# A change to a kernel

A Trainium2 kernel in Tile for eight cores. Each change is traced through the code before it is run; then its result is given, and at the end why.

## The inputs

From the reference program:

~~~python
D_MODEL = 2048
BATCH = 1
SEQ = 256
DEPTH = 1
ATTN_WIDTH = D_MODEL // 2
CONV_WIDTH = D_MODEL - ATTN_WIDTH
HEAD_DIM = 128
N_HEADS = ATTN_WIDTH // HEAD_DIM
IN_COLS = 3 * ATTN_WIDTH + 2 * CONV_WIDTH
BLOCK = 256
TOP_BLOCKS = 3
Q_CHUNK = 16
CONV_K = 31
N_BUCKETS = 32
MAX_DISTANCE = 128
N_GROUPS = 4
EXPERTS_PER_GROUP = 8
N_EXPERTS = N_GROUPS * EXPERTS_PER_GROUP
EXPERT_TOP_K = 2
D_EXPERT = 256
PLE_DIM = 256
ALPHA = (2 * DEPTH) ** 0.25
BETA = (8 * DEPTH) ** -0.25
LN_EPS = 1e-5
kernel_name = "hymba_moba_conformer_hmoe_deepnorm"
_drawn_inputs = setup_float32
def setup_float32(seed: int = 0) -> dict:
    key = jax.random.key(0)
    ks = jax.random.split(key, 24)
    f32 = jnp.float32
    nrm = lambda k, shape, s: jax.random.normal(k, shape, f32) * s
    return {
        "x": nrm(ks[0], (BATCH, SEQ, D_MODEL), 1.0),
        "p": nrm(ks[1], (DEPTH, BATCH, SEQ, PLE_DIM), 1.0),
        "w_in": nrm(ks[2], (DEPTH, D_MODEL, IN_COLS), D_MODEL ** -0.5),
        "conv_w": nrm(ks[3], (DEPTH, CONV_K, CONV_WIDTH), CONV_K ** -0.5),
        "conv_b": nrm(ks[4], (DEPTH, CONV_WIDTH), 0.02),
        "conv_ln_g": 1.0 + nrm(ks[5], (DEPTH, CONV_WIDTH), 0.02),
        "conv_ln_b": nrm(ks[6], (DEPTH, CONV_WIDTH), 0.02),
        "w_out": nrm(ks[7], (DEPTH, ATTN_WIDTH + CONV_WIDTH, D_MODEL), BETA * D_MODEL ** -0.5),
        "rel_bias": nrm(ks[8], (N_BUCKETS, N_HEADS), 0.5),
        "ln1_g": 1.0 + nrm(ks[9], (DEPTH, D_MODEL), 0.02),
        "ln1_b": nrm(ks[10], (DEPTH, D_MODEL), 0.02),
        "router_g_w": nrm(ks[11], (DEPTH, D_MODEL, N_GROUPS), D_MODEL ** -0.5),
        "router_g_b": nrm(ks[12], (DEPTH, N_GROUPS), 0.01),
        "router_e_w": nrm(ks[13], (DEPTH, D_MODEL, N_EXPERTS), D_MODEL ** -0.5),
        "router_e_b": nrm(ks[14], (DEPTH, N_EXPERTS), 0.01),
        "expert_w_gu": nrm(ks[15], (DEPTH, N_EXPERTS, D_MODEL, 2 * D_EXPERT), D_MODEL ** -0.5),
        "expert_w_down": nrm(ks[16], (DEPTH, N_EXPERTS, D_EXPERT, D_MODEL), BETA * D_EXPERT ** -0.5),
        "ln2_g": 1.0 + nrm(ks[17], (DEPTH, D_MODEL), 0.02),
        "ln2_b": nrm(ks[18], (DEPTH, D_MODEL), 0.02),
        "ple_w": nrm(ks[19], (DEPTH, PLE_DIM, D_MODEL), 0.5 * PLE_DIM ** -0.5),
        "ple_gate_w": nrm(ks[20], (DEPTH, D_MODEL, D_MODEL), D_MODEL ** -0.5),
    }
def setup_float32(seed=0):
    import zlib
    import numpy as np
    out = dict(_drawn_inputs(seed))
    spreads = {}
    factors = {'conv_b': 3.532,
     'conv_ln_g': 6.003,
     'conv_ln_b': 5.896,
     'router_g_b': 6.491,
     'router_e_b': 5.383,
     'ln2_g': 2.909,
     'ln2_b': 2.928}
    for name, (base, spread) in spreads.items():
        noise = np.random.default_rng([zlib.crc32(name.encode()), seed]).standard_normal(out[name].shape)
        drawn = base * np.exp(spread * noise) if base else spread * noise
        out[name] = __import__('jax').numpy.asarray(drawn.astype(out[name].dtype))
    for name, factor in factors.items():
        out[name] = (out[name] * factor).astype(out[name].dtype)
    return out
def setup_inputs():
    return {k: jnp.asarray(v).astype(jnp.bfloat16) for k, v in setup_float32(0).items()}
~~~

## The kernel

This version passes the check below.

~~~python
import math
import numpy as np
from concourse import mybir
import concourse.bass as bass
BF = mybir.dt.bfloat16
F32 = mybir.dt.float32
I32 = mybir.dt.int32
ALU = mybir.AluOpType
ACT = mybir.ActivationFunctionType
AX = mybir.AxisListType.X
MESH = ("core_a", "core_b", "hbm")
GROUPS = [list(range(8))]
ALPHA = 2.0 ** 0.25
EPS = 1e-5
NEG = -1e30
CAP = 64
def input_shard_spec():
    return {
        "conv_w": (None, None, MESH),
        "conv_b": (None, MESH),
        "conv_ln_g": (None, MESH),
        "conv_ln_b": (None, MESH),
        "rel_bias": (None, MESH),
        "expert_w_gu": (None, MESH, None, None),
        "expert_w_down": (None, MESH, None, None),
        "ple_w": (None, None, MESH),
        "ple_gate_w": (None, None, MESH),
    }
def _bucket_onehot():
    n_b, max_d = 32, 128
    x = np.arange(384)
    r = 255 - x
    n = np.maximum(r, 0)
    half = n_b // 2
    nf = np.maximum(n, half).astype(np.float32)
    large = half + (np.log(nf / np.float32(half)) / np.float32(math.log(max_d / half)) * np.float32(n_b - half)).astype(np.int32)
    large = np.minimum(large, n_b - 1)
    b = np.where(n < half, n, large)
    oh = np.zeros((33, 384), np.float32)
    for i in range(384):
        if r[i] >= 0:
            oh[b[i], i] = 1.0
        else:
            oh[32, i] = 1.0
    return oh
def kernel(tc, ins, outs):
    nc = tc.nc
    V, S, T, G = nc.vector, nc.scalar, nc.tensor, nc.gpsimd
    onehot_dram = nc.inline_tensor(_bucket_onehot(), name="bucket_onehot")
    sync_dep = mybir.DependencyInfo(mybir.DependencyClass.Sync, mybir.DependencyReason.DATA)
    def send(cc, k, out, in_, **pattern):
        inc = cc.remote_dma_broadcast_einops(out, in_, remote_sem=cc.sems[k], **pattern)
        cc.wait_inc(cc.sems[k], inc, acquire=[out])
    with (
        tc.sbuf_pool(name="w", bufs=1) as wp,
        tc.sbuf_pool(name="c", bufs=1) as cp,
        tc.sbuf_pool(name="a", bufs=1) as ap,
        tc.sbuf_pool(name="t", bufs=4) as tp_,
        tc.sbuf_pool(name="b", bufs=5) as bp,
        tc.psum_pool(name="ps_mm", bufs=4) as pmm,
        tc.psum_pool(name="ps_sm", bufs=1) as psm,
        tc.psum_pool(name="ps_wm", bufs=1) as pwm,
        tc.psum_pool(name="ps_tp", bufs=2) as ptp,
    ):
        pid = nc.sync.partition_id()
        def rstd_of(mean, msq, n, nm):
            v = ap.tile([128, n], F32, name=nm + "_v")
            V.tensor_tensor(v[:], mean, mean, op=ALU.mult)
            V.tensor_tensor(v[:], msq, v[:], op=ALU.subtract)
            V.tensor_scalar(v[:], v[:], 0.0, EPS, op0=ALU.max, op1=ALU.add)
            r = ap.tile([128, n], F32, name=nm + "_r")
            G.tensor_tensor(r[:], v[:], nhalf[:, 0:n], op=ALU.pow)
            return r
        wsrc = cp.tile([128, 512], BF, name="wsrc")
        V.memset(wsrc[:], 0.0)
        wps_ = pwm.tile([128, 512], F32, name="wm")
        def keep_clock(n, after=None, w=512):
            if after is None:
                for _ in range(n):
                    T.matmul(wps_[:, 0:w], wsrc[:, 0:128], wsrc[:, 0:w], start=True, stop=True)
            else:
                with tc.issue_after(after.ins):
                    for _ in range(n):
                        T.matmul(wps_[:, 0:w], wsrc[:, 0:128], wsrc[:, 0:w], start=True, stop=True)
        diag = bp.tile([128, 31, 128], BF, name="diag", tag="big")
        x = bp.tile([128, 2, 2048], BF, name="x", tag="big")
        paced = []
        def stream(out, in_, depth=3):
            d = nc.sync.dma_start(out=out, in_=in_)
            if len(paced) >= depth:
                tc.add_manual_dep(d.ins, paced[-depth].ins.name, sync_dep, reason="pace the weight stream")
            paced.append(d)
            return d
        relb = cp.tile([33, 1], BF, name="relb")
        V.memset(relb[:], NEG)
        S.dma_start(out=relb[0:32, :], in_=ins["rel_bias"][:, :])
        oh_f = cp.tile([33, 384], F32, name="oh_f")
        S.dma_start(out=oh_f[:], in_=onehot_dram[:])
        cstk = cp.tile([34, 128], BF, name="cstk")
        S.dma_start(out=cstk[0:31, :], in_=ins["conv_w"][0])
        S.dma_start(out=cstk[31:32, :], in_=ins["conv_b"][:, :])
        S.dma_start(out=cstk[32:33, :], in_=ins["conv_ln_g"][:, :])
        S.dma_start(out=cstk[33:34, :], in_=ins["conv_ln_b"][:, :])
        for c in range(4):
            nc.sync.dma_start(
                out=x[:, :, c * 512:(c + 1) * 512],
                in_=ins["x"][0, :, c * 512:(c + 1) * 512].rearrange("(i p) f -> p i f", p=128),
            )
        wi = wp.tile([128, 5, 16, 128], BF, name="wi", tag="wi")
        for j in (4, 3, 0, 1, 2):
            src = ins["w_in"][0, :, bass.ds(pid * 128 + j * 1024, 128)].rearrange("(k p) c -> p k c", p=128)
            for kh in range(2):
                stream(wi[:, j, kh * 8:kh * 8 + 8], src[:, kh * 8:kh * 8 + 8])
        wo = wp.tile([128, 2, 2048], BF, name="wo", tag="wo")
        for r in (1, 0):
            stream(wo[:, r, :], ins["w_out"][0, bass.ds(pid * 128 + r * 1024, 128), :])
        xown = ap.tile([128, 2, 256], BF, name="xown")
        for i in range(2):
            nc.sync.dma_start(
                out=xown[:, i, :],
                in_=ins["x"][0, bass.ds(pid * 16 + i * 128, 16), :].rearrange("a (q n) -> q a n", q=8),
            )
        lnp = {}
        def load_ln(nm):
            t = cp.tile([128, 256], BF, name=nm + "_t")
            src = ins[nm][0]
            nc.sync.dma_start(out=t[:], in_=bass.AP(tensor=src.tensor, offset=src.offset, ap=[[256, 8], [0, 16], [1, 256]]))
            lnp[nm] = t
        load_ln("ln1_g")
        load_ln("ln1_b")
        wrg = cp.tile([128, 8, 8], BF, name="wrg")
        nc.sync.dma_start(out=wrg[:], in_=ins["router_g_w"][0].rearrange("(q f h) e -> f q (h e)", q=8, h=2))
        wre = cp.tile([128, 8, 64], BF, name="wre")
        nc.sync.dma_start(out=wre[:], in_=ins["router_e_w"][0].rearrange("(q f h) e -> f q (h e)", q=8, h=2))
        rb = cp.tile([32, 36], BF, name="rb")
        nc.sync.dma_start(out=rb[:, 0:4], in_=ins["router_g_b"][0].partition_broadcast(32))
        nc.sync.dma_start(out=rb[:, 4:36], in_=ins["router_e_b"][0].partition_broadcast(32))
        wgu = []
        def load_gu(j):
            g = wp.tile([128, 16, 512], BF, name=f"wgu{j}", tag="wi" if j == 3 else f"wgu{j}")
            src = ins["expert_w_gu"][0, j].rearrange("(k p) c -> p k c", p=128)
            for k in range(8):
                stream(g[:, k * 2:(k + 1) * 2, :], src[:, k * 2:(k + 1) * 2, :])
            wgu.append(g)
        for j in range(3):
            load_gu(j)
        idb = cp.tile([128, 128], BF, name="idb")
        G.memset(idb[:], 1.0)
        G.affine_select(out=idb[:], in_=idb[:], pattern=[[-1, 128]], compare_op=ALU.is_equal, fill=0.0, base=0, channel_multiplier=1)
        idf = cp.tile([128, 128], F32, name="idf")
        V.tensor_copy(idf[:], idb[:])
        flip = cp.tile([128, 128], BF, name="flip")
        G.memset(flip[:], 1.0)
        G.affine_select(out=flip[:], in_=flip[:], pattern=[[1, 128]], compare_op=ALU.is_equal, fill=0.0, base=-127, channel_multiplier=1)
        upper = cp.tile([128, 128], BF, name="upper")
        G.memset(upper[:], 1.0)
        G.affine_select(out=upper[:], in_=upper[:], pattern=[[1, 128]], compare_op=ALU.is_gt, fill=0.0, base=0, channel_multiplier=-1)
        ones_b = cp.tile([128, 128], BF, name="ones_b")
        G.memset(ones_b[:], 1.0)
        ft = cp.tile([16, 8, 16], BF, name="ft")
        G.memset(ft[:], 1.0)
        G.affine_select(out=ft[:], in_=ft[:], pattern=[[0, 8], [1, 16]], compare_op=ALU.is_equal, fill=0.0, base=0, channel_multiplier=-1)
        nhalf = cp.tile([128, 2], F32, name="nhalf")
        G.memset(nhalf[:], -0.5)
        ones_f = cp.tile([128, 1], F32, name="ones_f")
        G.memset(ones_f[:], 1.0)
        ones128 = cp.tile([128, 128], F32, name="ones128")
        G.memset(ones128[:], 1.0)
        mean8 = cp.tile([8, 128], F32, name="mean8")
        G.memset(mean8[:], 1.0 / 1024.0)
        iota_i = cp.tile([128, CAP], I32, name="iota_i")
        G.iota(iota_i[:], pattern=[[1, CAP]], base=0, channel_multiplier=0)
        iota_f = cp.tile([128, CAP], F32, name="iota_f")
        G.tensor_copy(iota_f[:], iota_i[:])
        oh_b = cp.tile([33, 384], BF, name="oh_b")
        G.tensor_copy(oh_b[:], oh_f[:])
        cps = ptp.tile([128, 128], BF, name="tp")
        T.transpose(cps[:, 0:34], cstk[:], idb[0:34, 0:34])
        cpar = cp.tile([128, 34], F32, name="cpar")
        V.tensor_copy(cpar[:], cps[:, 0:34])
        cparh = cp.tile([128, 34], F32, name="cparh")
        V.tensor_scalar(cparh[:], cpar[:], 0.5, None, op0=ALU.mult)
        for k in range(20):
            G.tensor_scalar(diag[:, k, :], idb[:], cparh[:, k:k + 1], None, op0=ALU.mult)
        bps = psm.tile([128, 512], F32, name="sm")
        T.matmul(bps[0:1, 0:384], relb[:], oh_b[:], start=True, stop=True)
        rv = cp.tile([1, 384], BF, name="rv")
        V.tensor_copy(rv[:], bps[0:1, 0:384])
        hank = cp.tile([128, 256], BF, name="hank")
        rva = rv[:]
        S.dma_start(out=hank[:], in_=bass.AP(tensor=rva.tensor, offset=rva.offset, ap=[list(rva.ap[0]), [1, 128], [1, 256]]))
        xT = bp.tile([128, 16, 256], BF, name="xT", tag="big")
        for c in range(4):
            tp = ptp.tile([128, 4, 256], BF, name="tp")
            for kk in range(4):
                for i in range(2):
                    k = c * 4 + kk
                    T.transpose(tp[:, kk, i * 128:(i + 1) * 128], x[:, i, k * 128:(k + 1) * 128], idb[:])
            (V.tensor_copy if c % 2 == 0 else S.copy)(xT[:, c * 4:(c + 1) * 4, :], tp[:])
        keep_clock(16)
        st_r = ap.tile([8, 512], F32, name="st_r")
        cw = ap.tile([128, 2, 4], F32, name="cw")
        mixr = bp.tile([128, 8, 512], BF, name="mixr", tag="big")
        H = bp.tile([128, 8, 2, 256], BF, name="H", tag="big")
        with tc.collective(replica_groups=GROUPS, shared_outs=[st_r[:], mixr[:], H[:], cw[:]], sems=4) as ca:
            for k in range(20, 31):
                V.tensor_scalar(diag[:, k, :], idb[:], cparh[:, k:k + 1], None, op0=ALU.mult)
            def projT(j):
                ps = pmm.tile([128, 512], F32, name="mm")
                for k in range(16):
                    T.matmul(ps[:, 0:256], wi[:, j, k, :], xT[:, k, :], start=k == 0, stop=k == 15)
                return ps
            gps = projT(4)
            th = tp_.tile([128, 256], F32, name="th", tag="t1k")
            S.activation(th[:], gps[:, 0:256], ACT.Tanh, scale=0.5)
            aps = projT(3)
            upad = ap.tile([128, 288], BF, name="upad")
            V.memset(upad[:, 0:30], 0.0)
            V.scalar_tensor_tensor(upad[:, 30:286], th[:], 1.0, aps[:, 0:256], op0=ALU.add, op1=ALU.mult)
            qps = projT(0)
            qT = ap.tile([128, 256], BF, name="qT")
            S.activation(qT[:], qps[:, 0:256], ACT.Copy, scale=128.0 ** -0.5)
            kps = projT(1)
            kT = ap.tile([128, 256], BF, name="kT")
            V.tensor_copy(kT[:], kps[:, 0:256])
            yps = pmm.tile([128, 512], F32, name="mm")
            for k in range(31):
                T.matmul(yps[:, 0:256], diag[:, k, :], upad[:, k:k + 256], start=k == 0, stop=k == 30)
            yq = tp_.tile([128, 2, 256], F32, name="yq", tag="t2k")
            S.activation(yq[:, 0, :], yps[:, 0:256], ACT.Identity, bias=cpar[:, 31:32])
            S.activation(yq[:, 1, :], yps[:, 0:256], ACT.Square, bias=cpar[:, 31:32])
            stp = psm.tile([128, 512], F32, name="sm")
            T.matmul(stp[0:1, :], ones_f[:], yq[:].rearrange("p a b -> p (a b)"), start=True, stop=True)
            st_s = tp_.tile([1, 512], F32, name="st_s", tag="t2k")
            V.tensor_copy(st_s[:], stp[0:1, :])
            send(ca, 0, st_r[:], st_s[:], repeat="R p f -> S (R p) f")
            vps = pmm.tile([128, 512], F32, name="mm")
            for i in range(2):
                for k in range(16):
                    last_mm = T.matmul(vps[:, i * 128:(i + 1) * 128], xT[:, k, i * 128:(i + 1) * 128], wi[:, 2, k, :], start=k == 0, stop=k == 15)
            vt = ap.tile([128, 2, 128], BF, name="vt")
            V.tensor_copy(vt[:].rearrange("p a b -> p (a b)"), vps[:, 0:256])
            probs = ap.tile([128, 2, 256], BF, name="probs")
            for i in range(2):
                w = 128 * (i + 1)
                sp = pmm.tile([128, 512], F32, name="mm")
                T.matmul(sp[:, 0:w], qT[:, i * 128:(i + 1) * 128], kT[:, 0:w], start=True, stop=False)
                T.matmul(sp[:, 0:w], flip[:], hank[:, 128 * (1 - i):128 * (1 - i) + w], start=False, stop=True)
                mx = ap.tile([128, 1], F32, name=f"mx{i}")
                V.tensor_reduce(mx[:], sp[:, 0:w], axis=AX, op=ALU.max, negate=True)
                pe = tp_.tile([128, 256], F32, name=f"pe{i}", tag="t1k")
                sm = ap.tile([128, 1], F32, name=f"smx{i}")
                S.activation(pe[:, 0:w], sp[:, 0:w], ACT.Exp, bias=mx[:], accum_out=sm[:])
                rs = ap.tile([128, 1], F32, name=f"rs{i}")
                V.reciprocal(rs[:], sm[:])
                V.tensor_scalar(probs[:, i, 0:w], pe[:, 0:w], rs[:], None, op0=ALU.mult)
            ptt = ptp.tile([128, 3, 128], BF, name="tp")
            for n, (i, jt) in enumerate(((0, 0), (1, 0), (1, 1))):
                T.transpose(ptt[:, n, :], probs[:, i, jt * 128:(jt + 1) * 128], idb[:])
            pTt = ap.tile([128, 3, 128], BF, name="pTt")
            V.tensor_copy(pTt[:], ptt[:])
            ops_ = pmm.tile([128, 512], F32, name="mm")
            T.matmul(ops_[:, 0:128], vt[:, 0, :], pTt[:, 0, :], start=True, stop=True)
            T.matmul(ops_[:, 128:256], vt[:, 0, :], pTt[:, 1, :], start=True, stop=False)
            T.matmul(ops_[:, 128:256], vt[:, 1, :], pTt[:, 2, :], start=False, stop=True)
            catT = ap.tile([128, 2, 256], BF, name="catT")
            V.tensor_copy(catT[:, 0, :], ops_[:, 0:256])
            stb = psm.tile([128, 512], F32, name="sm")
            for i in range(2):
                for c in range(2):
                    T.matmul(stb[:, i * 2 + c:i * 2 + c + 1], st_r[:, c * 256 + i * 128:c * 256 + (i + 1) * 128], mean8[:, 0:1], start=True, stop=True)
            cst = ap.tile([128, 2, 2], F32, name="cst")
            V.tensor_copy(cst[:].rearrange("p i c -> p (i c)"), stb[:, 0:4])
            crs = rstd_of(cst[:, :, 0], cst[:, :, 1], 2, "cv")
            dg = tp_.tile([128, 2, 2, 128], F32, name="dg", tag="t2k")
            bst = psm.tile([128, 512], F32, name="sm")
            for i in range(2):
                V.tensor_scalar(dg[:, 0, i, :], idf[:], cst[:, i, 0:1], None, op0=ALU.mult)
                V.tensor_scalar(dg[:, 1, i, :], idf[:], crs[:, i:i + 1], None, op0=ALU.mult)
            T.matmul(bst[:], ones128[:], dg[:].rearrange("p c i t -> p (c i t)"), start=True, stop=True)
            yc = tp_.tile([128, 256], F32, name="yc", tag="t1k")
            V.tensor_tensor(yc[:], yq[:, 0, :], bst[:, 0:256], op=ALU.subtract)
            V.tensor_tensor(yc[:], yc[:], bst[:, 256:512], op=ALU.mult)
            V.tensor_scalar(yc[:], yc[:], cparh[:, 32:33], cparh[:, 33:34], op0=ALU.mult, op1=ALU.add)
            yt = tp_.tile([128, 256], F32, name="yt", tag="t1k")
            S.activation(yt[:], yc[:], ACT.Tanh)
            V.scalar_tensor_tensor(catT[:, 1, :], yt[:], 1.0, yc[:], op0=ALU.add, op1=ALU.mult)
            mixs = bp.tile([128, 8, 2, 256], BF, name="mixs", tag="big")
            n_ev = 0
            for i in range(2):
                for nb in range(4):
                    ps = pmm.tile([128, 512], F32, name="mm")
                    for r in range(2):
                        mix_mm = T.matmul(ps[:], catT[:, r, i * 128:(i + 1) * 128], wo[:, r, nb * 512:(nb + 1) * 512], start=r == 0, stop=r == 1)
                    (V.tensor_copy if n_ev % 2 == 0 else S.copy)(mixs[:, nb * 2:nb * 2 + 2, i, :], ps[:].rearrange("p (q n) -> p q n", q=2))
                    n_ev += 1
            keep_clock(60, last_mm, 256)
            load_gu(3)
            wdn = wp.tile([128, 8, 2048], BF, name="wdn")
            srd = ins["expert_w_down"][0].rearrange("j (k p) c -> p (j k) c", p=128)
            for nb in range(4):
                for jp in range(4):
                    stream(wdn[:, jp * 2:jp * 2 + 2, nb * 512:(nb + 1) * 512], srd[:, jp * 2:jp * 2 + 2, nb * 512:(nb + 1) * 512])
            send(ca, 1, mixr[:], mixs[:].rearrange("p q i n -> p q (i n)"), rearrange="R (S a) q f -> S (q a) R f", sizes={"a": 16, "q": 8})
            bps_ = psm.tile([128, 512], F32, name="sm")
            T.matmul(bps_[:, 0:128], ft[:].rearrange("p q a -> p (q a)"), ft[:].rearrange("p q a -> p (q a)"), start=True, stop=True)
            blk = cp.tile([128, 128], F32, name="blk")
            V.tensor_scalar(blk[:], bps_[:, 0:128], 1.0 / 2048.0, None, op0=ALU.mult)
            def stats_of(recv, resid, nm, prev_mm):
                ps = pmm.tile([128, 512], F32, name="mm")
                for r in range(8):
                    mm = T.matmul(ps[:], idb[:], recv[:, r, :], start=r == 0, stop=r == 7)
                keep_clock(16, prev_mm)
                st = ap.tile([128, 4], F32, name=nm + "st")
                z = tp_.tile([128, 2, 256], F32, name=nm + "z", tag="t2k")
                sq = tp_.tile([128, 2, 256], F32, name=nm + "sq", tag="t2k")
                for i in range(2):
                    V.scalar_tensor_tensor(z[:, i, :], resid[:, i, :], ALPHA, ps[:, i * 256:(i + 1) * 256], op0=ALU.mult, op1=ALU.add, accum_out=st[:, i:i + 1])
                    S.activation(sq[:, i, :], z[:, i, :], ACT.Square, accum_out=st[:, 2 + i:3 + i])
                sps = psm.tile([128, 512], F32, name="sm")
                T.matmul(sps[:, 0:4], blk[:], st[:], start=True, stop=True)
                ms = ap.tile([128, 4], F32, name=nm + "ms")
                V.tensor_copy(ms[:], sps[:, 0:4])
                return z, ms, mm
            h = ap.tile([128, 2, 256], F32, name="h")
            hb = ap.tile([128, 2, 256], BF, name="hb")
            z1, ms1, l1_mm = stats_of(mixr, xown, "l1", mix_mm)
            r1 = rstd_of(ms1[:, 0:2], ms1[:, 2:4], 2, "l1")
            for i in range(2):
                V.tensor_scalar(z1[:, i, :], z1[:, i, :], ms1[:, i:i + 1], r1[:, i:i + 1], op0=ALU.subtract, op1=ALU.mult)
                (V if i == 0 else G).tensor_tensor(z1[:, i, :], z1[:, i, :], lnp["ln1_g"][:], op=ALU.mult)
                (V if i == 0 else G).tensor_tensor(hb[:, i, :], z1[:, i, :], lnp["ln1_b"][:], op=ALU.add)
            hlo = ap.tile([128, 2, 256], BF, name="hlo")
            for i in range(2):
                V.tensor_tensor(h[:, i, :], z1[:, i, :], lnp["ln1_b"][:], op=ALU.add)
                V.tensor_tensor(hlo[:, i, :], h[:, i, :], hb[:, i, :], op=ALU.subtract)
            send(ca, 2, H[:].rearrange("p q i n -> p q (i n)"), hb[:].rearrange("p i n -> p (i n)"), repeat="R (q a) f -> S (R a) q f", sizes={"a": 16, "q": 8})
            wrb = cp.tile([128, 16, 36], BF, name="wrb")
            G.tensor_copy(wrb[:, :, 0:4], wrg[:].rearrange("p q (h e) -> p (q h) e", h=2))
            G.tensor_copy(wrb[:, :, 4:36], wre[:].rearrange("p q (h e) -> p (q h) e", h=2))
            hTs = []
            for src, nm in ((hb, "hi"), (hlo, "lo")):
                hps = ptp.tile([128, 512], BF, name="tp")
                for i in range(2):
                    for hf in range(2):
                        c = hf * 2 + i
                        T.transpose(hps[:, c * 128:(c + 1) * 128], src[:, i, hf::2], idb[:])
                hT = ap.tile([128, 2, 8, 2, 16], BF, name="hT" + nm)
                for hf in range(2):
                    (S.copy if hf == 0 else V.tensor_copy)(hT[:, hf].rearrange("p q i a -> p i q a"), hps[:, hf * 256:(hf + 1) * 256].rearrange("p (i q a) -> p i q a", i=2, q=8))
                hTs.append(hT)
            lps = psm.tile([128, 512], F32, name="sm")
            n_mm = 0
            for hT in hTs:
                for q in range(8):
                    for hf in range(2):
                        r_mm = T.matmul(lps[0:32, 0:36], hT[:, hf, q].rearrange("p i a -> p (i a)"), wrb[:, q * 2 + hf, :], start=n_mm == 0, stop=n_mm == 31)
                        n_mm += 1
            keep_clock(60, l1_mm, 128)
            lg = ap.tile([32, 36], F32, name="lg")
            V.tensor_tensor(lg[:], lps[0:32, 0:36], rb[:], op=ALU.add)
            gm = ap.tile([32, 1], F32, name="gm")
            V.tensor_reduce(gm[:], lg[:, 0:4], axis=AX, op=ALU.max)
            ngm = ap.tile([32, 1], F32, name="ngm")
            V.tensor_scalar(ngm[:], gm[:], -1.0, None, op0=ALU.mult)
            eg = ap.tile([32, 4], F32, name="eg")
            sg = ap.tile([32, 1], F32, name="sg")
            S.activation(eg[:], lg[:, 0:4], ACT.Exp, bias=ngm[:], accum_out=sg[:])
            gneg = ap.tile([32, 4], F32, name="gneg")
            V.tensor_scalar(gneg[:], lg[:, 0:4], gm[:], NEG, op0=ALU.is_lt, op1=ALU.mult)
            le = ap.tile([32, 4, 8], F32, name="le")
            V.tensor_tensor(le[:], lg[:, 4:36].rearrange("p (g e) -> p g e", g=4), gneg[:].unsqueeze(2).broadcast_to([32, 4, 8]), op=ALU.add)
            le2 = le[:].rearrange("p g e -> p (g e)")
            t8 = ap.tile([32, 8], F32, name="t8")
            V.max(t8[:], le2)
            ee = ap.tile([32, 1], F32, name="ee")
            S.activation(ee[:], t8[:, 0:1], ACT.Exp, scale=-1.0, bias=t8[:, 1:2])
            den = ap.tile([32, 1], F32, name="den")
            V.scalar_tensor_tensor(den[:], ee[:], 1.0, sg[:], op0=ALU.add, op1=ALU.mult)
            w12 = ap.tile([32, 2], F32, name="w12")
            V.reciprocal(w12[:, 0:1], den[:])
            V.tensor_tensor(w12[:, 1:2], w12[:, 0:1], ee[:], op=ALU.mult)
            c1 = ap.tile([32, 32], F32, name="c1")
            V.tensor_scalar(c1[:], le2, t8[:, 0:1], w12[:, 0:1], op0=ALU.is_equal, op1=ALU.mult)
            c2 = ap.tile([32, 32], F32, name="c2")
            V.tensor_scalar(c2[:], le2, t8[:, 1:2], w12[:, 1:2], op0=ALU.is_equal, op1=ALU.mult)
            V.tensor_tensor(c1[:], c1[:], c2[:], op=ALU.add)
            send(ca, 3, cw[:], c1[:], rearrange="R (i a) (S j) -> S (R a) i j", sizes={"i": 2, "a": 16, "j": 4})
        msk = ap.tile([128, 2, 4], BF, name="msk")
        V.tensor_scalar(msk[:], cw[:], 0.0, None, op0=ALU.is_gt)
        cps2 = psm.tile([128, 512], F32, name="sm")
        T.matmul(cps2[:, 0:4], upper[:], msk[:, 0, :], start=True, stop=True)
        T.matmul(cps2[:, 4:8], upper[:], msk[:, 1, :], start=True, stop=False)
        T.matmul(cps2[:, 4:8], ones_b[:], msk[:, 0, :], start=False, stop=True)
        pos = ap.tile([128, 8], F32, name="pos")
        V.scalar_tensor_tensor(pos[:], cps2[:, 0:8], 1.0, msk[:].rearrange("p i j -> p (i j)"), op0=ALU.add, op1=ALU.mult)
        V.tensor_scalar(pos[:], pos[:], -1.0, None, op0=ALU.add)
        P = ap.tile([128, 8, CAP], BF, name="P")
        for i in range(2):
            V.tensor_tensor(P[:, i * 4:i * 4 + 4], pos[:, i * 4:i * 4 + 4].unsqueeze(2).broadcast_to([128, 4, CAP]), iota_f[:].unsqueeze(1).broadcast_to([128, 4, CAP]), op=ALU.is_equal)
        PW = ap.tile([128, 8, CAP], F32, name="PW")
        G.tensor_tensor(PW[:], P[:], cw[:].rearrange("p i j -> p (i j)").unsqueeze(2).broadcast_to([128, 8, CAP]), op=ALU.mult)
        def Pi(t, i, st):
            return t[:, i * 4 + st * 2:i * 4 + st * 2 + 2, :].rearrange("p j s -> p (j s)")
        def Pall(t, i):
            return t[:, i * 4:(i + 1) * 4, :].rearrange("p j s -> p (j s)")
        xg = bp.tile([128, 16, 256], BF, name="xg", tag="big")
        for kb in range(8):
            ps = pmm.tile([128, 512], F32, name="mm")
            for kk in range(2):
                k = kb * 2 + kk
                for i in range(2):
                    T.matmul(ps[:, kk * 256:(kk + 1) * 256], H[:, k // 2, i, (k % 2) * 128:(k % 2 + 1) * 128], Pall(P, i), start=i == 0, stop=i == 1)
            (V.tensor_copy if kb % 2 == 0 else S.copy)(xg[:, kb * 2:(kb + 1) * 2, :].rearrange("p k s -> p (k s)"), ps[:])
        keep_clock(32, r_mm)
        wps = psm.tile([128, 512], F32, name="sm")
        for st in range(2):
            for i in range(2):
                T.matmul(wps[:, st:st + 1], Pi(PW, i, st), ones_f[:], start=i == 0, stop=i == 1)
        wslot = ap.tile([128, 2], F32, name="wslot")
        V.tensor_scalar(wslot[:], wps[:, 0:2], 0.5, None, op0=ALU.mult)
        tps = ptp.tile([128, 4, 128], BF, name="tp")
        for st in range(2):
            for i in range(2):
                T.transpose(tps[:, st * 2 + i, :], Pi(P, i, st), idb[:])
        PT = ap.tile([128, 4, 128], BF, name="PT")
        V.tensor_copy(PT[:], tps[:])
        load_ln("ln2_g")
        load_ln("ln2_b")
        wg = wp.tile([128, 16, 256], BF, name="wg", tag="wo")
        srg = ins["ple_gate_w"][0].rearrange("(k p) c -> p k c", p=128)
        for k in range(4):
            stream(wg[:, k * 4:(k + 1) * 4, :], srg[:, k * 4:(k + 1) * 4, :])
        wple = wp.tile([128, 2, 256], BF, name="wple")
        nc.sync.dma_start(out=wple[:], in_=ins["ple_w"][0].rearrange("(k p) c -> p k c", p=128))
        pt_in = ap.tile([128, 2, 256], BF, name="pt_in")
        nc.sync.dma_start(out=pt_in[:], in_=ins["p"][0, 0].rearrange("(i p) f -> p i f", p=128))
        gst = ap.tile([32, 128], BF, name="gst")
        nc.sync.dma_start(out=gst[0:16, :], in_=ins["ln2_g"][0].rearrange("(k p) -> k p", p=128))
        nc.sync.dma_start(out=gst[16:32, :], in_=ins["ln2_b"][0].rearrange("(k p) -> k p", p=128))
        gtp = ptp.tile([128, 32], BF, name="tp")
        T.transpose(gtp[:], gst[:], idb[0:32, 0:32])
        gcol = cp.tile([128, 32], F32, name="gcol")
        V.tensor_copy(gcol[:], gtp[:])
        yb = bp.tile([128, 2, 4, 512], BF, name="yb", tag="big")
        fs = bp.tile([128, 8, 2, 256], BF, name="fs", tag="big")
        acts = []
        for j in range(4):
            gp = pmm.tile([128, 4, CAP], F32, name="mm")
            for ft_ in range(4):
                for k in range(16):
                    T.matmul(gp[:, ft_, :], wgu[j][:, k, ft_ * 128:(ft_ + 1) * 128], xg[:, k, j * CAP:(j + 1) * CAP], start=k == 0, stop=k == 15)
            ath = ap.tile([128, 2, CAP], F32, name=f"ath{j}")
            S.activation(ath[:], gp[:, 0:2, :], ACT.Tanh, scale=0.5)
            av = ap.tile([128, 2, CAP], F32, name=f"av{j}")
            V.scalar_tensor_tensor(av[:], ath[:], 1.0, gp[:, 0:2, :], op0=ALU.add, op1=ALU.mult)
            at = ap.tile([128, 2, CAP], BF, name=f"at{j}")
            V.tensor_tensor(at[:], av[:], gp[:, 2:4, :], op=ALU.mult)
            acts.append(at)
        fr = bp.tile([128, 8, 512], BF, name="fr", tag="big")
        gT = bp.tile([128, 2, 8, 256], BF, name="gT", tag="big")
        h2c = ap.tile([128, 2, 256], BF, name="h2c")
        rst = ap.tile([128, 2], F32, name="rst")
        of = bp.tile([128, 2, 8, 256], BF, name="of", tag="big")
        with tc.collective(replica_groups=GROUPS, shared_outs=[fr[:], gT[:], h2c[:], of[:], rst[:]], sems=10) as cb:
            for nb in range(4):
                for st in range(2):
                    ps = pmm.tile([128, 512], F32, name="mm")
                    for jj in range(2):
                        j = st * 2 + jj
                        for k in range(2):
                            T.matmul(ps[jj * CAP:(jj + 1) * CAP, :], acts[j][:, k, :], wdn[:, j * 2 + k, nb * 512:(nb + 1) * 512], start=k == 0, stop=k == 1, tile_position=(0, jj * CAP))
                    if st == 0:
                        V.tensor_scalar(yb[:, st, nb, :], ps[:], wslot[:, st:st + 1], None, op0=ALU.mult)
                    else:
                        S.activation(yb[:, st, nb, :], ps[:], ACT.Copy, scale=wslot[:, st:st + 1])
                for i in range(2):
                    ps = pmm.tile([128, 512], F32, name="mm")
                    for st in range(2):
                        f_mm = T.matmul(ps[:], PT[:, st * 2 + i, :], yb[:, st, nb, :], start=st == 0, stop=st == 1)
                    (V.tensor_copy if i == 0 else S.copy)(fs[:, nb * 2:nb * 2 + 2, i, :], ps[:].rearrange("p (q n) -> p q n", q=2))
                send(cb, nb, fr[nb * 32:(nb + 1) * 32], fs[:, nb * 2:nb * 2 + 2].rearrange("p q i n -> p q (i n)"), rearrange="R (S a) q f -> S (q a) R f", sizes={"a": 16, "q": 2})
            gcb = cp.tile([128, 32], BF, name="gcb")
            V.tensor_copy(gcb[:], gtp[:])
            cbp = psm.tile([128, 512], F32, name="sm")
            for k in range(16):
                T.matmul(cbp[:, 0:256], gcb[:, 16 + k:17 + k].broadcast_to([128, 128]), wg[:, k, :], start=k == 0, stop=k == 15)
            cbc = ap.tile([128, 256], F32, name="cbc")
            S.copy(cbc[:], cbp[:, 0:256])
            for k in range(16):
                V.tensor_scalar(wg[:, k, :], wg[:, k, :], gcol[:, k:k + 1], None, op0=ALU.mult)
            z2, ms2, l2_mm = stats_of(fr, h, "l2", f_mm)
            zc = ap.tile([128, 2, 256], BF, name="zc")
            h2T = ap.tile([128, 2, 16, 2, 8], BF, name="h2T")
            for i in range(2):
                V.tensor_scalar(zc[:, i, :], z2[:, i, :], ms2[:, i:i + 1], None, op0=ALU.subtract)
                tp2 = ptp.tile([128, 2, 128], BF, name="tp")
                for hf in range(2):
                    T.transpose(tp2[:, hf, :], zc[:, i, hf * 128:(hf + 1) * 128], idb[:])
                S.copy(h2T[:, i].rearrange("p a h q -> p h q a"), tp2[:].rearrange("p h (q a) -> p h q a", q=8))
                send(cb, 4 + i, gT[:, i], h2T[:, i].rearrange("p a h q -> p (a h q)"), repeat="R p f -> S p R f")
            r2 = rstd_of(ms2[:, 0:2], ms2[:, 2:4], 2, "l2")
            send(cb, 9, rst[:], r2[0:16, :], repeat="R a i -> S (R a) i")
            h2b = ap.tile([128, 2, 256], BF, name="h2b")
            for i in range(2):
                V.tensor_scalar(z2[:, i, :], z2[:, i, :], ms2[:, i:i + 1], r2[:, i:i + 1], op0=ALU.subtract, op1=ALU.mult)
                V.tensor_tensor(z2[:, i, :], z2[:, i, :], lnp["ln2_g"][:], op=ALU.mult)
                V.tensor_tensor(h2b[:, i, :], z2[:, i, :], lnp["ln2_b"][:], op=ALU.add)
            send(cb, 6, h2c[:].rearrange("p i n -> p (i n)"), h2b[:].rearrange("p i n -> p (i n)"), rearrange="R (S a) f -> S (R a) f", sizes={"a": 16})
            pT = ap.tile([128, 2, 256], BF, name="pT")
            pps = ptp.tile([128, 2, 256], BF, name="tp")
            for i in range(2):
                for k in range(2):
                    T.transpose(pps[:, k, i * 128:(i + 1) * 128], pt_in[:, i, k * 128:(k + 1) * 128], idb[:])
            S.copy(pT[:], pps[:])
            pwp = psm.tile([128, 512], F32, name="sm")
            for i in range(2):
                for k in range(2):
                    T.matmul(pwp[:, i * 256:(i + 1) * 256], pT[:, k, i * 128:(i + 1) * 128], wple[:, k, :], start=k == 0, stop=k == 1)
            pw = tp_.tile([128, 2, 256], F32, name="pw", tag="t2k")
            S.activation(pw[:].rearrange("p i n -> p (i n)"), pwp[:], ACT.Copy, scale=0.5)
            osb = ap.tile([128, 2, 256], BF, name="osb")
            for i in range(2):
                gv = gT[:, i].rearrange("p r (a h q) -> p (r a) h q", h=2, q=8)
                ps = pmm.tile([128, 512], F32, name="mm")
                for k in range(16):
                    T.matmul(ps[:, 0:256], gv[:, :, k % 2, k // 2], wg[:, k, :], start=k == 0, stop=k == 15)
                if i == 0:
                    keep_clock(60, l2_mm, 128)
                tg = tp_.tile([128, 256], F32, name=f"tg{i}", tag="t1k")
                V.scalar_tensor_tensor(tg[:], ps[:, 0:256], rst[:, i:i + 1], cbc[:], op0=ALU.mult, op1=ALU.add)
                S.activation(tg[:], tg[:], ACT.Tanh, scale=0.5)
                V.scalar_tensor_tensor(tg[:], tg[:], 1.0, pw[:, i, :], op0=ALU.add, op1=ALU.mult)
                V.tensor_tensor(osb[:, i, :], tg[:], h2c[:, i, :], op=ALU.add)
                send(cb, 7 + i, of[:, i], osb[:, i, :], repeat="R p n -> S p R n")
                nc.sync.dma_start(out=outs[0][0, i * 128:(i + 1) * 128, :], in_=of[:, i].rearrange("p r n -> p (r n)"))
~~~

## The check

Each version is built for the chip and then run in the instruction-level simulator with its race detector on. The run must end, and the outputs must be finite and agree with the reference within bounds. A version can fail by a data race, a semaphore race, a deadlock, NaN or inf, wrong values, a read of memory that it has not written, or a refusal by the build. The simulator fills memory that was never written with NaN and refuses most reads of bytes that still belong to an earlier tile. Tile gives a tile its slot at its first write; tiles of one tag take their slots in the order in which the code first writes them, while other ready work may be reordered; a deadlock over slots is found when the kernel is built.

## Change 1, to the kernel above

~~~diff
--- before.py
+++ after.py
@@ -392,39 +392,86 @@
         T.matmul(cps2[:, 0:4], upper[:], msk[:, 0, :], start=True, stop=True)
         T.matmul(cps2[:, 4:8], upper[:], msk[:, 1, :], start=True, stop=False)
         T.matmul(cps2[:, 4:8], ones_b[:], msk[:, 0, :], start=False, stop=True)
+        T.matmul(cps2[:, 8:12], ones_b[:], msk[:, 0, :], start=True, stop=False)
+        T.matmul(cps2[:, 8:12], ones_b[:], msk[:, 1, :], start=False, stop=True)
         pos = ap.tile([128, 8], F32, name="pos")
         V.scalar_tensor_tensor(pos[:], cps2[:, 0:8], 1.0, msk[:].rearrange("p i j -> p (i j)"), op0=ALU.add, op1=ALU.mult)
         V.tensor_scalar(pos[:], pos[:], -1.0, None, op0=ALU.add)
+        most = ap.tile([1, 1], F32, name="most")
+        V.tensor_reduce(most[:], cps2[0:1, 8:12], axis=AX, op=ALU.max)
+        most_i = ap.tile([1, 1], I32, name="most_i")
+        V.tensor_copy(most_i[:], most[:])
         P = ap.tile([128, 8, CAP], BF, name="P")
-        for i in range(2):
-            V.tensor_tensor(P[:, i * 4:i * 4 + 4], pos[:, i * 4:i * 4 + 4].unsqueeze(2).broadcast_to([128, 4, CAP]), iota_f[:].unsqueeze(1).broadcast_to([128, 4, CAP]), op=ALU.is_equal)
         PW = ap.tile([128, 8, CAP], F32, name="PW")
-        G.tensor_tensor(PW[:], P[:], cw[:].rearrange("p i j -> p (i j)").unsqueeze(2).broadcast_to([128, 8, CAP]), op=ALU.mult)
+        xg = bp.tile([128, 16, 256], BF, name="xg", tag="big")
+        fx = bp.tile([128, 8, 2, 256], BF, name="fx", tag="big")
+        G.memset(fx[:], 0.0)
+        yb = bp.tile([128, 2, 4, 512], BF, name="yb", tag="big")
+        fs = bp.tile([128, 8, 2, 256], BF, name="fs", tag="big")
+        wslot = ap.tile([128, 2], F32, name="wslot")
+        PT = ap.tile([128, 4, 128], BF, name="PT")
+        aths = [ap.tile([128, 2, CAP], F32, name=f"ath{j}") for j in range(4)]
+        avs = [ap.tile([128, 2, CAP], F32, name=f"av{j}") for j in range(4)]
+        acts = [ap.tile([128, 2, CAP], BF, name=f"at{j}") for j in range(4)]
         def Pi(t, i, st):
             return t[:, i * 4 + st * 2:i * 4 + st * 2 + 2, :].rearrange("p j s -> p (j s)")
         def Pall(t, i):
             return t[:, i * 4:(i + 1) * 4, :].rearrange("p j s -> p (j s)")
-        xg = bp.tile([128, 16, 256], BF, name="xg", tag="big")
-        for kb in range(8):
-            ps = pmm.tile([128, 512], F32, name="mm")
-            for kk in range(2):
-                k = kb * 2 + kk
+        def gate_up(fill):
+            for i in range(2):
+                V.tensor_tensor(P[:, i * 4:i * 4 + 4], pos[:, i * 4:i * 4 + 4].unsqueeze(2).broadcast_to([128, 4, CAP]), iota_f[:].unsqueeze(1).broadcast_to([128, 4, CAP]), op=ALU.is_equal)
+            G.tensor_tensor(PW[:], P[:], cw[:].rearrange("p i j -> p (i j)").unsqueeze(2).broadcast_to([128, 8, CAP]), op=ALU.mult)
+            for kb in range(8):
+                ps = pmm.tile([128, 512], F32, name="mm")
+                for kk in range(2):
+                    k = kb * 2 + kk
+                    for i in range(2):
+                        T.matmul(ps[:, kk * 256:(kk + 1) * 256], H[:, k // 2, i, (k % 2) * 128:(k % 2 + 1) * 128], Pall(P, i), start=i == 0, stop=i == 1)
+                (V.tensor_copy if kb % 2 == 0 else S.copy)(xg[:, kb * 2:(kb + 1) * 2, :].rearrange("p k s -> p (k s)"), ps[:])
+            if fill:
+                keep_clock(56, r_mm, 128)
+            wps = psm.tile([128, 512], F32, name="sm")
+            for st in range(2):
                 for i in range(2):
-                    T.matmul(ps[:, kk * 256:(kk + 1) * 256], H[:, k // 2, i, (k % 2) * 128:(k % 2 + 1) * 128], Pall(P, i), start=i == 0, stop=i == 1)
-            (V.tensor_copy if kb % 2 == 0 else S.copy)(xg[:, kb * 2:(kb + 1) * 2, :].rearrange("p k s -> p (k s)"), ps[:])
-        keep_clock(32, r_mm)
-        wps = psm.tile([128, 512], F32, name="sm")
-        for st in range(2):
-            for i in range(2):
-                T.matmul(wps[:, st:st + 1], Pi(PW, i, st), ones_f[:], start=i == 0, stop=i == 1)
-        wslot = ap.tile([128, 2], F32, name="wslot")
-        V.tensor_scalar(wslot[:], wps[:, 0:2], 0.5, None, op0=ALU.mult)
-        tps = ptp.tile([128, 4, 128], BF, name="tp")
-        for st in range(2):
-            for i in range(2):
-                T.transpose(tps[:, st * 2 + i, :], Pi(P, i, st), idb[:])
-        PT = ap.tile([128, 4, 128], BF, name="PT")
-        V.tensor_copy(PT[:], tps[:])
+                    T.matmul(wps[:, st:st + 1], Pi(PW, i, st), ones_f[:], start=i == 0, stop=i == 1)
+            V.tensor_scalar(wslot[:], wps[:, 0:2], 0.5, None, op0=ALU.mult)
+            tps = ptp.tile([128, 4, 128], BF, name="tp")
+            for st in range(2):
+                for i in range(2):
+                    T.transpose(tps[:, st * 2 + i, :], Pi(P, i, st), idb[:])
+            V.tensor_copy(PT[:], tps[:])
+            for j in range(4):
+                gp = pmm.tile([128, 4, CAP], F32, name="mm")
+                for ft_ in range(4):
+                    for k in range(16):
+                        T.matmul(gp[:, ft_, :], wgu[j][:, k, ft_ * 128:(ft_ + 1) * 128], xg[:, k, j * CAP:(j + 1) * CAP], start=k == 0, stop=k == 15)
+                S.activation(aths[j][:], gp[:, 0:2, :], ACT.Tanh, scale=0.5)
+                V.scalar_tensor_tensor(avs[j][:], aths[j][:], 1.0, gp[:, 0:2, :], op0=ALU.add, op1=ALU.mult)
+                V.tensor_tensor(acts[j][:], avs[j][:], gp[:, 2:4, :], op=ALU.mult)
+        def down(nb, emit):
+            for st in range(2):
+                ps = pmm.tile([128, 512], F32, name="mm")
+                for jj in range(2):
+                    j = st * 2 + jj
+                    for k in range(2):
+                        T.matmul(ps[jj * CAP:(jj + 1) * CAP, :], acts[j][:, k, :], wdn[:, j * 2 + k, nb * 512:(nb + 1) * 512], start=k == 0, stop=k == 1, tile_position=(0, jj * CAP))
+                S.activation(yb[:, st, nb, :], ps[:], ACT.Copy, scale=wslot[:, st:st + 1])
+            for i in range(2):
+                ps = pmm.tile([128, 512], F32, name="mm")
+                for st in range(2):
+                    mm = T.matmul(ps[:], PT[:, st * 2 + i, :], yb[:, st, nb, :], start=st == 0, stop=st == 1)
+                add = fx[:, nb * 2:nb * 2 + 2, i, :]
+                V.tensor_tensor((fs if emit else fx)[:, nb * 2:nb * 2 + 2, i, :], ps[:].rearrange("p (q n) -> p q n", q=2), add, op=ALU.add)
+            return mm
+        most_v = nc.values_load(most_i[:], engines=[mybir.EngineType.PE, mybir.EngineType.DVE, mybir.EngineType.Activation, mybir.EngineType.Pool], min_val=0, max_val=256)
+        with tc.If(most_v > CAP):
+            for extra in range(1, 256 // CAP):
+                V.tensor_scalar(pos[:], pos[:], -float(CAP), None, op0=ALU.add)
+                gate_up(False)
+                for nb in range(4):
+                    down(nb, False)
+            V.tensor_scalar(pos[:], pos[:], 256.0 - CAP, None, op0=ALU.add)
+        gate_up(False)
         load_ln("ln2_g")
         load_ln("ln2_b")
         wg = wp.tile([128, 16, 256], BF, name="wg", tag="wo")
@@ -442,43 +489,14 @@
         T.transpose(gtp[:], gst[:], idb[0:32, 0:32])
         gcol = cp.tile([128, 32], F32, name="gcol")
         V.tensor_copy(gcol[:], gtp[:])
-        yb = bp.tile([128, 2, 4, 512], BF, name="yb", tag="big")
-        fs = bp.tile([128, 8, 2, 256], BF, name="fs", tag="big")
-        acts = []
-        for j in range(4):
-            gp = pmm.tile([128, 4, CAP], F32, name="mm")
-            for ft_ in range(4):
-                for k in range(16):
-                    T.matmul(gp[:, ft_, :], wgu[j][:, k, ft_ * 128:(ft_ + 1) * 128], xg[:, k, j * CAP:(j + 1) * CAP], start=k == 0, stop=k == 15)
-            ath = ap.tile([128, 2, CAP], F32, name=f"ath{j}")
-            S.activation(ath[:], gp[:, 0:2, :], ACT.Tanh, scale=0.5)
-            av = ap.tile([128, 2, CAP], F32, name=f"av{j}")
-            V.scalar_tensor_tensor(av[:], ath[:], 1.0, gp[:, 0:2, :], op0=ALU.add, op1=ALU.mult)
-            at = ap.tile([128, 2, CAP], BF, name=f"at{j}")
-            V.tensor_tensor(at[:], av[:], gp[:, 2:4, :], op=ALU.mult)
-            acts.append(at)
         fr = bp.tile([128, 8, 512], BF, name="fr", tag="big")
-        gT = bp.tile([128, 2, 8, 256], BF, name="gT", tag="big")
+        gT = wp.tile([128, 2, 8, 256], BF, name="gT", tag="wgu0")
         h2c = ap.tile([128, 2, 256], BF, name="h2c")
         rst = ap.tile([128, 2], F32, name="rst")
-        of = bp.tile([128, 2, 8, 256], BF, name="of", tag="big")
+        of = wp.tile([128, 2, 8, 256], BF, name="of", tag="wgu1")
         with tc.collective(replica_groups=GROUPS, shared_outs=[fr[:], gT[:], h2c[:], of[:], rst[:]], sems=10) as cb:
             for nb in range(4):
-                for st in range(2):
-                    ps = pmm.tile([128, 512], F32, name="mm")
-                    for jj in range(2):
-                        j = st * 2 + jj
-                        for k in range(2):
-                            T.matmul(ps[jj * CAP:(jj + 1) * CAP, :], acts[j][:, k, :], wdn[:, j * 2 + k, nb * 512:(nb + 1) * 512], start=k == 0, stop=k == 1, tile_position=(0, jj * CAP))
-                    if st == 0:
-                        V.tensor_scalar(yb[:, st, nb, :], ps[:], wslot[:, st:st + 1], None, op0=ALU.mult)
-                    else:
-                        S.activation(yb[:, st, nb, :], ps[:], ACT.Copy, scale=wslot[:, st:st + 1])
-                for i in range(2):
-                    ps = pmm.tile([128, 512], F32, name="mm")
-                    for st in range(2):
-                        f_mm = T.matmul(ps[:], PT[:, st * 2 + i, :], yb[:, st, nb, :], start=st == 0, stop=st == 1)
-                    (V.tensor_copy if i == 0 else S.copy)(fs[:, nb * 2:nb * 2 + 2, i, :], ps[:].rearrange("p (q n) -> p q n", q=2))
+                f_mm = down(nb, True)
                 send(cb, nb, fr[nb * 32:(nb + 1) * 32], fs[:, nb * 2:nb * 2 + 2].rearrange("p q i n -> p q (i n)"), rearrange="R (S a) q f -> S (q a) R f", sizes={"a": 16, "q": 2})
             gcb = cp.tile([128, 32], BF, name="gcb")
             V.tensor_copy(gcb[:], gtp[:])
~~~

### Trace

1. The diff, hunk by hunk.
- `cps2[:, 8:12]` receives two matmuls with `ones_b`; tag "sm", one bank.
- `most` and `most_i` are added, each [1,1].
- `xg`, `yb`, `fs` (tag "big", 5 slots) are declared earlier, and `fx` with `G.memset(fx[:], 0.0)` is new. `wslot`, `PT`, `aths`, `avs`, `acts` are declared earlier.
- Routing, gather and gate/up become `gate_up(fill)`. The down projection becomes `down(nb, emit)`. `keep_clock(32, r_mm)` is dropped.
- `values_load` on four engines feeds `tc.If(most_v > CAP)`, which holds three extra passes. `gate_up(False)` follows it.
- `gT` moves to tag "wgu0" and `of` to "wgu1". The old `yb`, `fs` and `acts` code goes. The loop calls `down(nb, True)`.

2. The count matmuls. Does `start=True` on columns 8:12 damage the group in 4:8? The Trainium skill's page on PSUM says that a first matmul clears written-bits over the whole 2 KiB bank on its quadrants, but not data. The group in 4:8 has had both of its matmuls by then (`ones_b[:], msk[:, 0, :], start=False, stop=True`), so nothing more accumulates there. The group in 8:12 opens with overwrite and its second matmul adds. All six matmuls depend on the same `msk` write and sit on the in-order TensorE queue. Columns 0:8 keep their data for `pos`.

3. The maximum. `ones_b` is [128,128], so row 0 of 8:12 holds the full count per expert over 256 tokens. `V.tensor_reduce(most[:], cps2[0:1, 8:12], axis=AX, op=ALU.max)` reads PSUM along the free dimension on VectorE, which is legal. The copy to I32 converts an exact small integer. `most_i` is therefore written before `values_load`. Its bounds 0 and 256 cover every possible count.

4. Which path runs? The old code held only CAP = 64 slots per expert and passed. A token chooses one of 4 groups and 2 of its 8 experts, so the mean is 256·2/32 = 16 tokens per expert. The small router biases (0.01·6.5) do not lift that near 64. The block is most likely skipped on all eight cores.

5. If it were taken: `pos` falls by 64 for extra = 1, 2, 3, reaching −192, and `256.0 - CAP` = +192 restores it exactly. Pass 1 matches ranks 64..127, pass 3 matches 192..255. Unselected tokens hold −1 or lower and never equal an iota of 0..63. Each pass recomputes `P`, `PW`, `wslot`, `PT`, `xg` and `acts`, then `down(nb, False)` adds into `fx`. Before the final pass `pos` is back at its first value.

6. Values on the skipped path. `add = fx[:, nb * 2:nb * 2 + 2, i, :]` is zero from the memset, so `fs` = ps + 0 rounded to BF, the same as the former copy. Shapes are [128,2,256] for output, PSUM view and `add`. Only one tensor input is in PSUM, as VectorE requires. The memset is on GpSimd into SBUF, legal. `yb` for `st == 0` now uses the ACT copy with a pointer scale, the form `st == 1` already used, and computes the same product.

7. Are conditionally written tiles read unwritten when the block is skipped? The unconditional `gate_up(False)` writes `P`, `PW`, all 8 pairs of `xg`, `wslot`, `PT`, and `aths`, `avs`, `acts` for j = 0..3. `down(0..3, True)` writes `yb[:, st, nb, :]` just before its PT matmuls. Each reader has an unconditional writer ahead of it; `fx` has its memset.

8. Slots of "big". Order: `x`, `diag`, `xT`, `mixr`, `H` fill five. `mixs`, then `fx`, then `xg` take the three given up by `diag`, `x`, `xT`. `yb` (first written inside the block) needs one of `mixr` or `mixs`; `mixr` ends with the l1 matmuls and `mixs` with send 1, both in `ca` before the block. `fr` takes the other. Live inside the block: `H`, `fx`, `xg`, `yb`, which is four. At `cb`, `H` and `xg` are dead after the last `gate_up`, so `fs` takes one of them. The set `fx`, `yb`, `fs`, `fr` is four, so no cycle, whichever of `fs` and `fr` comes first.

9. A subtler question: `yb`'s first write, with its slot wait, lies in a block that may be skipped; is the later write still ordered after the old tile's readers? For `mixr`, its readers are l1 matmuls on TensorE; `yb`'s ACT write reads a PSUM result of much later matmuls on that in-order engine, so data order covers it. `xg` has the same cover over `x`, `xT`, `diag`. If `yb` holds `mixs`'s slot, the reader is send 1's DMA, and Tile's handling of waits around conditional blocks orders it. The printed lines do not show that handling; Tile is documented to generate all semaphores and to schedule the block as one unit. No failure is shown here.

10. `gT` in "wgu0" and `of` in "wgu1". Sizes are 2·8·256·2 = 8192 B against 16·512·2 = 16384 B, so they fit. The last readers of `wgu[0]` and `wgu[1]` are the gate/up matmuls of the final `gate_up`, before `cb`. Could a peer write `gT` while this core still reads weights? Both are in `shared_outs`, so the collective's ready signal follows their allocation, which follows the release. Nothing that releases those weights depends on `cb`, so no circular wait arises.

11. PSUM tags. `cps2` is read by `pos` and `most` before the next "sm" tile. Each `gate_up` takes one `wps` and one `tps`, released by `wslot` and `PT`. `gp` and the `down` tiles rotate through four banks. `gtp` is held until `gcb` with a second "tp" slot left, after `tps` is released. Total is 4+1+1+2 = 8 banks, unchanged.

12. SBUF space. Pool w: 20480+8192+49152+32768+1024 = 111616 B. Pool b: 40960. Pool t: 4096+8192 = 12288. Pool c, with 32 B padding: about 13760. Pool a: about 33400, including 64 B for `most` and `most_i`. The sum is about 212000 B against about 212,800 B. The margin is about 800 B and the growth is 64 B, so it fits.

13. Engines inside the block: only T, V, S and G instructions; no DMA, no send. The four in `values_load` are exactly those. SP's weight streams lie outside. How `tc.If` treats an engine with no loaded value is not printed. The removed `keep_clock(32, r_mm)` only wrote `wps_`, which nobody reads. `f_mm` is the return of `down(3, True)`, so `stats_of(fr, h, "l2", f_mm)` has its operand.

14. Weighing. No certain fault was found. The riskiest new access is the unconditional `yb` and `xg` write into slots first claimed in a conditional block; the lines `gate_up(False)` and `f_mm = down(nb, True)` rewrite the contents, and TensorE order covers most of the reuse. The residue is builder behaviour around `values_load` and `tc.If`, and a race through `mixs`'s slot. The forecast is a pass.

Verdict before the run: it passes the check (chance of passing: 71 in 100).

### Result

The version passed the check.

## Why change 1 passed

A near version deadlocked:

~~~text
concourse.bass_interp.DeadlockException: Deadlock detected!
Tile fs_893 (needed by I-2548, InstTensorTensor from kernel.py::464) is waiting for a slot of tag 'big' of pool 'b' (bufs=5); all of that tag's slots are held by fr_2526, fx_890, gT_2527, of_2530, yb_892.
Tile mm_2577 (needed by I-2578, InstMatmult from kernel.py::457) is waiting for a slot of tag 'mm' (without tag= or offset=, a tile's tag is its name) of pool 'ps_mm' (bufs=4); all of that tag's slots are held by mm_2545, mm_2549, mm_2567, mm_2571.
If the tiles on a line above must be live at the same time, raise bufs= for their tag or give some of them another tag.
[cut]
~~~

From that version to this one:

~~~diff
--- before.py
+++ after.py
@@ -491,8 +491,8 @@
         V.tensor_copy(gcol[:], gtp[:])
         fr = bp.tile([128, 8, 512], BF, name="fr", tag="big")
-        gT = bp.tile([128, 2, 8, 256], BF, name="gT", tag="big")
+        gT = wp.tile([128, 2, 8, 256], BF, name="gT", tag="wgu0")
         h2c = ap.tile([128, 2, 256], BF, name="h2c")
         rst = ap.tile([128, 2], F32, name="rst")
-        of = bp.tile([128, 2, 8, 256], BF, name="of", tag="big")
+        of = wp.tile([128, 2, 8, 256], BF, name="of", tag="wgu1")
         with tc.collective(replica_groups=GROUPS, shared_outs=[fr[:], gT[:], h2c[:], of[:], rst[:]], sems=10) as cb:
             for nb in range(4):
~~~

The tight place is tag "big" of pool `b`, which has `bufs=5`. The old kernel needed exactly five slots in `cb`: `yb`, `fs`, `fr`, `gT` and `of`. The change adds `fx`, which `down` reads in `add = fx[:, nb * 2:nb * 2 + 2, i, :]` up to the last `nb`, so six would be live.

The near version kept `gT` and `of` on "big". Its message names the holders: `fr`, `fx`, `gT`, `of`, `yb`. `fs` waits at I-2548, an InstTensorTensor, which is the add inside `down`. The tiles in `shared_outs` had their slots before `fs` was first written. None could be given up: `down` still reads `fx` and `yb`, and `gT` and `of` are used after the layer-norm sums, which need `fr`, which needs the sends of `fs`. The second message line, four `mm` tiles held, is likely the same stall seen from PSUM.

Here `tag="wgu0"` and `tag="wgu1"` leave `fx`, `yb`, `fs` and `fr`: four of five. Each moved tile is 8192 B in a 16384 B slot, and the last reader of `wgu[0]` and `wgu[1]` is the final `gate_up(False)`, which waits for nothing in `cb`.

The rule, from the message: tiles of one tag that are live together cannot exceed `bufs`.

On a chip. No chip run of this version is shown, and a pass in the simulator leaves that open.

The trace in hindsight. Step 8 decided it, counting `fx`, `yb`, `fs`, `fr` as four in five slots; step 10 closed the new tags. Step 2 has one false count: "all six matmuls" are five, one on 0:4, two on 4:8 and two on 8:12; nothing turns on it. The totals of step 12 hold: 111616 + 40960 + 12288 + 13760 + about 33400 B is under about 212,800.

Steps 9 and 13 left the builder's handling of waits and engines around `tc.If` open. The pass settles that the checker accepts it for these inputs. Step 4 makes it likely that the block was skipped, so the arithmetic of the taken arm in step 5 was likely not run. The trace did not count the six that the old tags would have needed.

To carry over. When a change adds a tile that lives into a collective, count the tiles of its tag live there, with every `shared_outs` tile held from entry, against `bufs`. For a tile moved to another tag, check its size and that the slot's last reader does not wait on that collective.
